# A change to a kernel

A Trainium2 kernel in raw Bass. Each change is traced through the code before it is run; then its result is given, and at the end why.

## The inputs

From the reference program:

~~~python
D_MODEL = 1024
BATCH = 1
SEQ = 512
DEPTH = 2
EPS = 1e-6
GRID_W = 64
POOL_WINDOWS = (2, 4, 8, 16)
N_POOL_GROUPS = 4
POOL_GROUP_DIM = D_MODEL // 8
POOL_DIM = N_POOL_GROUPS * POOL_GROUP_DIM
ATT_HEADS = 8
ATT_KV_HEADS = 2
ATT_HEAD_DIM = D_MODEL // 16
ATT_Q_DIM = ATT_HEADS * ATT_HEAD_DIM
ATT_KV_DIM = ATT_KV_HEADS * ATT_HEAD_DIM
Q_BLOCK = 128
ROPE_THETA = 10000.0
EVEN_IN_DIM = POOL_DIM + ATT_Q_DIM + 2 * ATT_KV_DIM
EVEN_MIX_DIM = POOL_DIM + ATT_Q_DIM
MLSTM_HEADS = 8
MLSTM_QK_DIM = D_MODEL // 16
MLSTM_V_DIM = D_MODEL // 8
MLSTM_QK_WIDTH = MLSTM_HEADS * MLSTM_QK_DIM
MLSTM_V_WIDTH = MLSTM_HEADS * MLSTM_V_DIM
N_GATES = 4 * MLSTM_HEADS
ODD_IN_DIM = 2 * MLSTM_QK_WIDTH + 2 * MLSTM_V_WIDTH + N_GATES
CONV_K = 5
CHUNK = 128
FFN_HIDDEN = -(-8 * D_MODEL // (3 * 256)) * 256
DEPTH_2 = 1
CHUNK_2 = 64
N_MEM = 256
MEM_HEADS = 4
MEM_HEAD_DIM = D_MODEL // MEM_HEADS
MIX_WIDTH = D_MODEL
HG_WIDTH = MIX_WIDTH // 2
HG_HEADS = 4
SB_HEADS = 8
SB_BLOCK = 128
def setup_inputs(seed=0):
    out = dict(first_inputs(seed))
    for name, value in second_inputs(seed + 1).items():
        if name != "x":
            out[name + "_2"] = value
    return out
def setup_inputs(seed=0):
    import zlib
    import numpy as np
    out = dict(_drawn_inputs(seed))
    spreads = {}
    factors = {'ev_b_pool': 4.911,
     'ev_q_gain': 8.0,
     'ev_k_gain': 8.0,
     'od_conv_b': 8.0,
     'ffn1_norm_2': 8.0,
     'mix_norm_2': 4.08,
     'hg_gnorm_2': 8.0,
     'sb_gnorm_2': 45.242,
     'mem_q_norm_2': 8.0,
     'mem_kv_norm_2': 8.0,
     'ffn2_norm_2': 25.141}
    for name, (base, spread) in spreads.items():
        noise = np.random.default_rng([zlib.crc32(name.encode()), seed]).standard_normal(out[name].shape)
        drawn = base * np.exp(spread * noise) if base else spread * noise
        out[name] = __import__('jax').numpy.asarray(drawn.astype(out[name].dtype))
    for name, factor in factors.items():
        out[name] = (out[name] * factor).astype(out[name].dtype)
    return out
~~~

## The kernel

This version passes the check below. Parts that the changes do not touch are left out, as marked.

~~~python
from contextlib import ExitStack, contextmanager
import numpy as np
import concourse.bass as bass
from concourse import mybir
ALU = mybir.AluOpType
ACT = mybir.ActivationFunctionType
AX = mybir.AxisListType
F32 = mybir.dt.float32
F32R = mybir.dt.float32r
I32 = mybir.dt.int32
P = 128
D = 1024
S = 512
KC = D // P
TB = S // P
FF = 2816
FB = FF // P
N_MEM = 256
# ... lines 19 to 22 left out
ADA_UNITS = 2 * 3 * KC
# ... lines 24 to 54 left out
LEVELS = 7
MIX_TABLES = (LEVELS + 1) * P + S
class Steps:
    def __init__(self, eng, sem):
        self.eng, self.sem, self.n, self.loop = eng, sem, 0, 0
    def add(self, ins):
        ins.then_inc(self.sem, 1)
        self.n += 1
    def settle(self):
        self.eng.wait_ge(self.sem, self.loop + self.n)
    def link(self, ins):
        self.add(ins)
        self.settle()
def program(nc, xT, memT, stream, params, tables, even_tables, mix_tables, w_pool, outT):
    ctx = ExitStack()
    with ctx:
# ... lines 71 to 77 left out
        h_hi = place("h_hi", [P, KC, S], F32R)
        h_lo = place("h_lo", [P, KC, S], F32R)
# ... lines 80 to 87 left out
        small = place("small", [P, 512])
# ... lines 89 to 92 left out
        def area(start, *shape):
            n = int(np.prod(shape))
            assert start + n <= WORK, (start, shape)
            v = work[:, start:start + n]
            if len(shape) == 2:
                v = v.rearrange("p (a b) -> p a b", a=shape[0])
            if len(shape) == 3:
                v = v.rearrange("p (a b c) -> p a b c", a=shape[0], b=shape[1])
            return v
# ... lines 102 to 105 left out
        bank = ctx.enter_context(nc.psum_tensor("bank", [P, 8, 512], F32))
# ... lines 107 to 111 left out
        ident, ones = table("ident"), table("ones")
        eps = col("eps")
        sems = {}
        def sem(name):
            assert name not in sems, name
            sems[name] = ctx.enter_context(nc.semaphore(name))
            return sems[name]
        setup_loaded = sem("setup_loaded")
        even_loaded = sem("even_loaded")
        mix_loaded = sem("mix_loaded")
        mem_loaded = sem("mem_loaded")
# ... lines 123 to 125 left out
        lo_split = sem("lo_split")
        unit_used = sem("unit_used")
        x_ready = sem("x_ready")
        stored = sem("stored")
        def slot(m):
            return m % 2
        def split_hi(act, m, i=0):
            act.wait_ge(landed[slot(m)], 16 * ((ADA_UNITS + m) // 2 + 1) + 16 * i)
            if m >= 2:
                act.wait_ge(unit_used, m - 1 + 2 * i)
            nc.scalar.activation(w_hi[:, slot(m), :], raw[:, slot(m), :], ACT.Copy).then_inc(hi_split, 1)
        def split_lo(dve, m, i=0):
            dve.wait_ge(hi_split, m + 1 + 2 * i)
            nc.vector.tensor_tensor(w_lo[:, slot(m), :], raw[:, slot(m), :], w_hi[:, slot(m), :],
                                    ALU.subtract).then_inc(lo_split, 1)
        def split_next_hi(act, m, i=0):
            if m + 2 < n_units:
                split_hi(act, m + 2, i)
        def split_next_lo(dve, m, i=0):
            if m + 2 < n_units:
                split_lo(dve, m + 2, i)
        def three_passes(out, stationary, moving, first, last):
            nc.tensor.matmul(out, stationary[0], moving[0], start=first, stop=False)
            nc.tensor.matmul(out, stationary[0], moving[1], start=False, stop=False)
            return nc.tensor.matmul(out, stationary[1], moving[0], start=False, stop=last)
        def unit_cols(m):
            return [w[:, slot(m), :].rearrange("p (k n) -> p k n", k=KC) for w in (w_hi, w_lo)]
        def features(pe, m, block, out, wait_chunk=None, src=None, i=0):
            hh, hl = src or (h_hi, h_lo)
            wh, wl = unit_cols(m)
            c0 = block * P
            for k in range(KC):
                if wait_chunk:
                    wait_chunk(pe, k)
# ... lines 160 to 165 stand in the diff
            for t in range(blocks):
                r = slice(t * P, t * P + P)
                for k in range(KC):
                    last = three_passes(out[:, t, :], (hh[:, k, r], hl[:, k, r]),
                                        (wh[:, k, c0:c0 + n], wl[:, k, c0:c0 + n]), k == 0, k == KC - 1)
            return last
        def two_banks(m, blocks=TB, n=256):
            b = 2 * slot(m)
            return bank[:, b:b + 2, :].rearrange("p a n -> p (a n)")[:, 0:blocks * n].rearrange(
                "p (t n) -> p t n", t=blocks)
        class Conditioning:
# ... lines 177 to 185 left out
            def vector(self, dve, st):
                dve.wait_ge(setup_loaded, 48)
                dve.wait_ge(self.silu_done, 1)
                def pair_of_thirds(i, first):
                    for r in range(2):
                        for k in range(KC):
# ... lines 192 to 198 left out
                            else:
                                dve.wait_ge(ada_used, n + 2 * KC * i)
                                ins = nc.vector.scalar_tensor_tensor(self.acc[:, r, :], raw[:, n % 2, :],
# ... lines 202 to 214 left out
            def tensor(self, pe):
                pe.wait_ge(setup_loaded, 48)
                for q in range(6):
                    pe.wait_ge(ada_used, KC * (q + 1))
                    for b in range(16):
                        last = nc.tensor.matmul(bank[:, 0, 16 * q + b:16 * q + b + 1],
                                                self.acc[:, q % 2, b * P:b * P + P], ones[:, 0:1],
                                                start=True, stop=True)
                    last.then_inc(self.summed, 1)
# ... lines 224 to 252 stand in the diff
                for k in range(KC):
# ... lines 254 to 288 stand in the diff
                    dve.wait_ge(unit_used, m + 1)
                    for b in range(2):
# ... lines 291 to 306 stand in the diff
        gated = sem("gated")
        g_hi_done = sem("g_hi_done")
        g_ready = sem("g_ready")
        down_block = sem("down_block")
        class FeedForward:
            silu, gu = area(2 * FB * S, 2, S), area(2 * FB * S + 2 * S, 2, S)
            def __init__(self, name, gate, norm):
                self.m0, self.gate, self.norm = FIRST_UNIT[name], gate, norm
                self.md = self.m0 + FB
                self.j0 = FB * ffns[0]
                self.f = ffns[0]
# ... lines 318 to 323 stand in the diff
                    act.wait_ge(unit_used, m + 1 + 2 * i)
                    nc.scalar.activation(self.silu[:, r, :], bank[:, b, :], ACT.Silu).then_inc(silu_done, 1)
                    act.wait_ge(gated, self.j0 + r + 1 + 2 * i)
                    nc.scalar.activation(g_hi[:, bass.ds(2 * i + r, 1), :], self.gu[:, r:r + 1, :],
                                         ACT.Copy).then_inc(g_hi_done, 1)
                    split_next_hi(act, m, i)
                with act.Fori(0, FB // 2) as i:
                    block(0, i)
                    block(1, i)
                def rows(d, i):
                    act.wait_ge(unit_used, self.md + d + 1 + 2 * i)
                    split_next_hi(act, self.md + d, i)
                rows(0, 0)
                with act.Fori(0, 4) as i:
# ... lines 338 to 344 stand in the diff
                    dve.wait_ge(silu_done, self.j0 + r + 1 + 2 * i)
                    nc.vector.tensor_tensor(self.gu[:, r, :], self.silu[:, r, :], bank[:, b + 1, :],
                                            ALU.mult).then_inc(gated, 1)
                    dve.wait_ge(g_hi_done, self.j0 + r + 1 + 2 * i)
                    nc.vector.tensor_tensor(g_lo[:, bass.ds(2 * i + r, 1), :], self.gu[:, r:r + 1, :],
                                            g_hi[:, bass.ds(2 * i + r, 1), :], ALU.subtract).then_inc(g_ready, 1)
                    split_next_lo(dve, m, i)
                with dve.Fori(0, FB // 2) as i:
                    block(0, i)
                    block(1, i)
                split_next_lo(dve, self.md)
# ... lines 356 to 361 stand in the diff
                    else:
# ... lines 363 to 379 stand in the diff
                with pe.Fori(1, FB // 2) as i:
                    block(0, i)
                    block(1, i)
                def rows(d, i, first=False, end=False):
                    m = self.md + d
# ... lines 385 to 393 stand in the diff
                                            (g_hi[:, c, :], g_lo[:, c, :]), first and k == 0, end and k == 1)
# ... lines 395 to 402 stand in the diff
                rows(9, 0)
                rows(10, 0, end=True)
        tails = [0]
        tail_cols = 0
        class ToFeatures:
            def __init__(self, name, rows, first, n, group=None, squares=None, gate=None, gain=None, banks=(4, 5),
                         ready=None):
                self.rows, self.first, self.n, self.group, self.squares = rows, first, n, group, squares
                self.gate, self.gain, self.banks, self.ready = gate, gain, banks, ready
                self.count = TB * n * P // group if group else 0
                self.sq = sem(name + "_sq")
                self.ss = sem(name + "_ss")
                self.root = sem(name + "_root")
                self.rows_ready = sem(name + "_rows_ready")
                self.turned = sem(name + "_turned")
                self.hi = sem(name + "_hi")
                self.lo = sem(name + "_lo")
                self.sums, self.roots, self.inv = (small[:, a:a + self.count] for a in (0, 64, 128))
# ... lines 421 to 424 left out
            def scalar_norm(self, act):
                if self.group:
                    self.ready(act)
                    nc.scalar.activation(self.squares, self.flat(self.rows), ACT.Square).then_inc(self.sq, 1)
                    act.wait_ge(self.ss, 1)
                    nc.scalar.activation(self.roots, self.sums, ACT.Sqrt, bias=eps,
                                         scale=1.0 / self.group).then_inc(self.root, 1)
            def vector_norm(self, dve, st):
                if self.group:
                    dve.wait_ge(self.sq, 1)
                    nc.vector.tensor_reduce(self.sums, self.squares.rearrange("p (a g) -> p a g", g=self.group),
                                            AX.X, ALU.add).then_inc(self.ss, 1)
                    dve.wait_ge(self.root, 1)
# ... lines 438 to 456 left out
            def vector(self, dve, st):
                self.vector_norm(dve, st)
                for b in range(self.n):
# ... lines 460 to 462 left out
                    if self.gain:
                        ins = nc.vector.scalar_tensor_tensor(out, src, self.gain(b), hi, ALU.mult, ALU.subtract)
                    else:
                        ins = nc.vector.tensor_tensor(out, src, hi, ALU.subtract)
# ... lines 467 to 479 left out
            def wait_chunk(self, eng, k):
                if self.first <= k < self.first + self.n:
                    eng.wait_ge(self.lo, k - self.first + 1)
        class Softmax:
            def __init__(self, name, n, keys, scale, scores, values, out, n_out, p, pt, ready):
                self.n, self.keys, self.scale, self.scores, self.values, self.out = n, keys, scale, scores, values, out
                self.n_out, self.p, self.pt, self.ready = n_out, p, pt, ready
                (self.scored, self.max_done, self.p_done, self.turned, self.pt_done, self.summed,
                 self.out_done) = (sem(name + s) for s in ("_scored", "_max_done", "_p_done", "_turned", "_pt_done",
                                                           "_summed", "_out_done"))
                self.mx, self.nm, self.rs, self.rc = (small[:, 192 + 32 * a:224 + 32 * a] for a in range(4))
# ... lines 491 to 550 left out
        class Even:
# ... lines 552 to 559 left out
            sq = area(11264, 5, S)
            qn = area(13824, 5, S)
            counts, cos, sin, wp = (area(16384, 4, S), area(18432, S), area(18944, S), area(19456, 4, P))
            inv, t = area(19968, S), area(20480, 2, S)
            p, pt = area(21504, 2, S), area(22528, 2, S)
            out = area(23552, TB, 4 * P)
            def __init__(self, norm):
# ... lines 567 to 574 left out
                def scores(s):
                    head, t = s // TB, s % TB
                    b, half = head // 2, slice(64 * (head % 2), 64 * (head % 2) + 64)
                    return [(self.qk[half, b, t * P:t * P + P], self.qk[half, 4, :])]
                def values(s, k):
                    half = 64 * ((s // TB) % 2)
# ... lines 581 to 588 left out
            def wait_chunk(self, eng, k):
                if k < 4:
                    eng.wait_ge(self.mix_lo, k + 1)
                else:
                    self.tail.wait_chunk(eng, k)
            def scalar(self, act, st):
# ... lines 595 to 612 left out
                nc.scalar.activation(self.sq.rearrange("p a n -> p (a n)"), self.qk.rearrange("p a n -> p (a n)"),
                                     ACT.Square).then_inc(self.sq_done, 1)
                act.wait_ge(self.ms_mm, 1)
                nc.scalar.activation(self.t[0:16, 0, :], bank[0:16, 4, :], ACT.Sqrt, bias=par[0:16, PCOL["eps"]:PCOL["eps"] + 1],
                                     scale=1.0 / 64).then_inc(self.rooted, 1)
                for g in range(4):
                    act.wait_ge(self.pool_out, g + 1)
                    nc.scalar.activation(h_hi[:, g, :], self.mixed[:, g, :], ACT.Copy).then_inc(self.mix_hi, 1)
                self.softmax.scalar(act, st)
                self.tail.scalar(act, st)
            def vector(self, dve, st):
                for u in range(5):
                    if u == 1:
                        dve.wait_ge(unit_used, self.m0 + 1)
# ... lines 627 to 647 left out
                nc.vector.reciprocal(self.inv[0:16, :], self.t[0:16, 0, :]).then_inc(self.inv_done, 1)
# ... lines 649 to 675 left out
            def tensor(self, pe):
                for u in range(5):
                    m, b = self.m0 + u, 2 * slot(self.m0 + u)
                    pe.wait_ge(lo_split, m + 1)
                    if u >= 2:
# ... lines 681 to 690 stand in the diff
                pair = table("pair_rows")
                for b in range(5):
                    last = nc.tensor.matmul(bank[0:16, 4, :], pair[:, 15 - 2 * b:31 - 2 * b], self.sq[:, b, :],
                                            start=(b == 0), stop=(b == 4))
# ... lines 695 to 700 left out
                pe.wait_ge(self.inv_done, 1)
                def spread(b):
                    if b >= 2:
                        pe.wait_ge(self.normed, b - 1)
                    rows = table("pair_spread")[0:16, b * P:b * P + P]
# ... lines 706 to 719 left out
        class Mlstm:
            R, H, PAD = 40, 8, 4
# ... lines 722 to 730 left out
            md = area(21568, 2, S)
            m = area(22592, S)
            acc = area(23104, 2, S)
            def __init__(self, norm):
                self.norm, self.m0 = norm, FIRST_UNIT["odd_in"]
                (self.s_evac, self.s_sel, self.s_abs, self.s_ln, self.s_em, self.s_em_in, self.s_cols_mm, self.s_cols,
                 self.s_conv, self.s_silu, self.s_scored, self.s_spread, self.s_masked, self.s_weights, self.s_se,
                 self.s_summed, self.s_out) = (
                    sem("mlstm_" + n) for n in ("evac", "sel", "abs", "ln", "em", "em_in", "cols_mm", "cols", "conv",
                                                "silu", "scored", "spread", "masked", "weights", "se", "summed",
                                                "out"))
                self.tail = ToFeatures("mlstm_rows", self.out, 0, 8, group=P, squares=self.squares, gate=self.o,
                                       gain=lambda b: col("head_gain", b), banks=(0, 1),
                                       ready=lambda act: act.wait_ge(self.s_out, 2 * self.H))
                self.gcol, self.emcol = small[:, 320:480], small[:, 160:320]
            def span(self, d, a):
                return (a * P, S) if d == 0 else (0, (a + 1) * P)
            def wait_chunk(self, eng, k):
                self.tail.wait_chunk(eng, k)
            def scalar(self, act, st):
                R = self.R
                for u in range(13):
# ... lines 753 to 772 left out
                    if u == 2:
                        act.wait_ge(self.s_abs, 1)
                        st.link(nc.scalar.activation(self.ex[0:R, :], self.ab[0:R, :], ACT.Exp, scale=-1.0))
                        nc.scalar.activation(self.ln[0:R, :], self.ex[0:R, :], ACT.Ln, bias=1.0).then_inc(self.s_ln, 1)
# ... lines 777 to 779 left out
                    if u == 7:
                        for c in range(8):
                            act.wait_ge(self.s_conv, c + 1)
                            nc.scalar.activation(self.qk[:, c, :], self.acc_of(c), ACT.Silu,
                                                 bias=col("conv_b", c)).then_inc(self.s_silu, 1)
                act.wait_ge(self.s_cols, 1)
                for q in range(2 * self.H):
# ... lines 787 to 791 left out
                    for a in range(TB):
                        lo, hi = self.span(d, a)
                        seg = self.e[:, q % 2, self.SEG[d][a]:self.SEG[d][a] + hi - lo]
                        bias = self.gcol[:, a * R + r:a * R + r + 1]
                        at_ = a * P - lo
                        ins = nc.scalar.activation(seg[:, at_:at_ + P], self.md[:, q % 2, a * P:a * P + P], ACT.Exp,
                                                   bias=bias, scale=-1.0)
                        if hi - lo > P:
                            st.add(ins)
                            rest = (P, hi - lo) if d == 0 else (0, hi - lo - P)
                            ins = nc.scalar.activation(seg[:, rest[0]:rest[1]],
                                                       bank[:, 4 + q % 2, lo + rest[0]:lo + rest[1]], ACT.Exp,
                                                       bias=bias, scale=-1.0)
# ... lines 805 to 811 left out
            def vector(self, dve, st):
                R = self.R
                rows = (slice(0, 8), slice(32, 40))
                for u in range(13):
# ... lines 816 to 850 left out
                    if 1 <= u < 5:
                        dve.wait_ge(self.s_evac, u + 1)
                        for c in (2 * u - 2, 2 * u - 1):
                            acc = self.acc_of(c)
                            for j in range(5):
# ... lines 856 to 859 left out
                                else:
                                    ins = nc.vector.scalar_tensor_tensor(acc, src, w, acc, ALU.mult, ALU.add)
# ... lines 862 to 984 left out
        class Hgrn:
# ... lines 986 to 996 left out
            def __init__(self, norm):
                self.norm, self.m0 = norm, FIRST_UNIT["mix_in"]
                (self.s_evac, self.s_f, self.s_lf, self.s_b, self.s_diff, self.s_e, self.s_kq, self.s_mm, self.s_cp,
                 self.s_summed, self.s_out, self.s_lb) = (
                    sem("hgrn_" + n) for n in ("evac", "f", "lf", "b", "diff", "e", "kq", "mm", "cp", "summed", "out",
                                               "lb"))
                self.tail = ToFeatures("hgrn_rows", self.out, 0, 4, group=P, squares=self.squares, gate=self.gate,
                                       gain=lambda b: col("hg_gnorm", b), banks=(0, 1),
                                       ready=lambda act: act.wait_ge(self.s_out, self.H))
                self.lb, self.one_lb = small[:, 192:196], small[:, 196:200]
                self.lbt = small[:, 200:224]
                self.tot01 = small[:, 224:228]
            def scalar(self, act, st):
# ... lines 1010 to 1030 left out
                for h in range(self.H):
                    bh = self.b[:, h, :]
                    for l in range(self.STEPS):
# ... lines 1034 to 1051 left out
                        for t, (sign, bias) in enumerate(parts):
                            ins = nc.scalar.activation(e[:, t * P:t * P + P], bh[:, t * P:t * P + P], ACT.Exp,
                                                       bias=bias, scale=sign)
# ... lines 1055 to 1066 left out
            def vector(self, dve, st):
# ... lines 1068 to 1078 left out
                dve.wait_ge(mix_loaded, 16)
# ... lines 1080 to 1132 left out
            def keep(self, dve, g):
# ... lines 1134 to 1144 left out
                if l < LEVELS:
                    dve.wait_ge(self.s_cp, h * (self.STEPS + 1) + l + 1)
                    nc.vector.copy_predicated(near, self.masks[:, l:l + 1, :].bitcast(I32).to_broadcast([P, TB, P]),
                                              src.rearrange("p (a t) -> p a t", a=TB)).then_inc(self.s_cp, 1)
                elif l == LEVELS:
                    nc.vector.tensor_copy(far[:, 0:256], src[:, 0:256]).then_inc(self.s_cp, 1)
                else:
                    nc.vector.tensor_copy(far[:, 256:768], src).then_inc(self.s_cp, 1)
            def tensor(self, pe):
                for u in range(14):
                    m, b = self.m0 + u, 2 * slot(self.m0 + u)
# ... lines 1156 to 1163 stand in the diff
                    last.then_inc(unit_used, 1)
                pe.wait_ge(self.s_evac, 14)
                for g in range(self.H * self.STEPS):
                    h, l = g // self.STEPS, g % self.STEPS
# ... lines 1168 to 1209 left out
        class Stick:
# ... lines 1211 to 1218 left out
            def __init__(self, hgrn):
                self.hg = hgrn
                (self.s_z, self.s_abs, self.s_ln, self.s_l, self.s_suf, self.s_x, self.s_nx, self.s_a, self.s_o,
                 self.s_out) = (sem("stick_" + n) for n in ("z", "abs", "ln", "l", "suf", "x", "nx", "a", "o", "out"))
                self.squares = area(6144 + 2048, 2048)
                self.tail = ToFeatures("stick_rows", self.out, 4, 4, group=64, squares=self.squares,
                                       gain=lambda b: col("sb_gnorm", b), banks=(0, 1),
                                       ready=lambda act: act.wait_ge(self.s_out, self.H))
# ... lines 1227 to 1230 left out
            def wait_chunk(self, eng, k):
                self.hg.tail.wait_chunk(eng, k)
                self.tail.wait_chunk(eng, k)
            def tensor(self, pe):
                pe.wait_ge(self.hg.tail.lo, 4)
                for i in range(self.H + 2):
                    h = i
                    if h < self.H:
                        half = slice(64 * (h % 2), 64 * (h % 2) + 64)
# ... lines 1240 to 1271 left out
            def vector(self, dve, st):
                for i in range(self.H + 1):
# ... lines 1274 to 1284 left out
                    if h >= 0:
# ... lines 1286 to 1292 left out
                        for a in range(TB):
                            ins = nc.vector.tensor_tensor(z[:, self.diag(a)], z[:, self.diag(a)], table("neg_strict"),
# ... lines 1295 to 1300 left out
                    if h < self.H:
# ... lines 1302 to 1304 left out
                        for a in range(TB):
                            ins = nc.vector.tensor_tensor(l[:, self.diag(a)], l[:, self.diag(a)], table("strict"),
# ... lines 1307 to 1312 left out
            def scalar(self, act, st):
                for i in range(self.H + 2):
                    h = i
                    if h < self.H:
# ... lines 1317 to 1319 left out
                        nc.scalar.activation(e, e, ACT.Ln, bias=1.0).then_inc(self.s_ln, 1)
# ... lines 1321 to 1326 left out
                        act.wait_ge(self.s_o, h + 1)
                        nc.scalar.activation(self.out[:, :, h * 64:h * 64 + 64],
                                             bank[:, 6 + h % 2, 0:256].rearrange("p (t n) -> p t n", t=TB),
                                             ACT.Copy).then_inc(self.s_out, 1)
# ... lines 1331 to 1336 stand in the diff
            def scalar(self, act, st):
                self.hg.scalar(act, st)
                self.hg.tail.scalar(act, st)
                self.sb.scalar(act, st)
# ... lines 1341 to 1347 left out
        class Memory:
            HEADS = 4
            mt, sq, t = area(8192, KC, N_MEM), area(10240, KC, N_MEM), area(12288, KC, N_MEM)
# ... lines 1351 to 1354 left out
            root, rstd = area(23552, N_MEM), area(23808, N_MEM)
            def __init__(self, norm):
                self.norm, self.m0 = norm, FIRST_UNIT["mem_kv"]
                (self.s_sq, self.s_ms, self.s_root, self.s_scaled, self.s_hi, self.s_lo, self.s_evac) = (
                    sem("mem_" + n) for n in ("sq", "ms", "root", "scaled", "hi", "lo", "evac"))
                def scores(s):
                    h, t = s // TB, s % TB
                    return [(self.q[:, 2 * h + c, t * P:t * P + P], self.kt[:, 2 * h + c, :]) for c in range(2)]
                def values(s, k):
                    h = s // TB
                    return self.v[:, k, 256 * h:256 * h + 256]
                def out(s):
                    h, t = s // TB, s % TB
                    return self.out[:, t, 256 * h:256 * h + 256]
                self.softmax = Softmax("mem", self.HEADS * TB, N_MEM, 256 ** -0.5, scores, values, out, 256, self.p,
                                       self.pt, lambda pe: pe.wait_ge(self.s_evac, 12))
                self.tail = ToFeatures("mem_rows", self.out, 0, KC,
                                       ready=lambda pe: pe.wait_ge(self.softmax.out_done, self.HEADS * TB))
                self.wait_chunk = self.tail.wait_chunk
            def scalar(self, act, st):
                act.wait_ge(mem_loaded, 16)
                nc.scalar.activation(self.sq.rearrange("p a n -> p (a n)"), self.mt.rearrange("p a n -> p (a n)"),
                                     ACT.Square).then_inc(self.s_sq, 1)
                act.wait_ge(self.s_ms, 1)
                nc.scalar.activation(self.root, bank[:, 5, 0:N_MEM], ACT.Sqrt, bias=eps, scale=1.0 / D).then_inc(
# ... lines 1380 to 1397 left out
            def vector(self, dve, st):
                dve.wait_ge(mem_loaded, 16)
# ... lines 1400 to 1412 left out
            def tensor(self, pe):
# ... lines 1414 to 1419 left out
                for u in range(12):
                    m, b = self.m0 + u, 2 * slot(self.m0 + u)
                    pe.wait_ge(lo_split, m + 1)
                    if u >= 2:
                        pe.wait_ge(self.s_evac, u - 1)
                    if u < 4:
                        features(pe, m, 0, bank[:, b, 0:N_MEM], src=(mem_hi, mem_lo))
# ... lines 1427 to 1434 stand in the diff
                self.tail.tensor(pe)
        def shift_of(layer, part):
            return lambda k: mod[:, 48 * layer + 8 * part + k:48 * layer + 8 * part + k + 1]
        def scale_of(layer, part):
            return lambda k: mod1[:, 48 * layer + 8 * part + k:48 * layer + 8 * part + k + 1]
        def gain_of(name):
            return lambda k: col(name, k)
        def constant(name):
            return lambda k: col(name)
        DOWN, OUT = 0, 4
        stages = [Conditioning()]
        def add(stage):
            stages.append(stage)
# ... lines 1448 to 1475 stand in the diff
            for dst, src in ((par, params), (tab, tables)):
                sp.dma_start(dst[:, :], src[:, :]).then_inc(setup_loaded, 16)
            sp.dma_start(x[:, :, :], xT[:, :, :]).then_inc(setup_loaded, 16)
            def load(n, at_unit, r):
                sp.dma_start(raw[:, r, :], stream[at_unit, :, :].rearrange("o p n -> p (o n)")).then_inc(landed[r], 16)
            for n in range(2):
                load(n, slice(n, n + 1), n)
            with sp.Fori(1, ADA_UNITS // 2) as i:
                for r in range(2):
                    sp.wait_ge(ada_used, 2 * i + r - 1)
                    load(r, bass.ds(2 * i + r, 1), r)
            for m in range(2):
                sp.wait_ge(ada_used, ADA_UNITS - 1 + m)
                load(m, slice(ADA_UNITS + m, ADA_UNITS + m + 1), m)
            with sp.Fori(1, n_units // 2) as i:
# ... lines 1491 to 1496 stand in the diff
            sp.wait_ge(stored, 16 * KC)
        @block.gpsimd
        def _(pool):
# ... lines 1500 to 1509 stand in the diff
            for stage in stages:
                stage.scalar(act, st)
        @block.vector
        def _(dve):
            st = Steps(dve, sem("dve_steps"))
            for stage in stages:
                stage.vector(dve, st)
# ... lines 1517 to 1530 left out
def build_stream(i):
# ... lines 1532 to 1534 left out
    even = np.concatenate([w[:, 0:512], heads, w[:, 1024:]], axis=1)
    wo = i["ev_w_out"][0]
    even_out = np.concatenate([wo[0:512], wo[512:].reshape(2, 4, 64, D).transpose(1, 0, 2, 3).reshape(512, D)], axis=0)
    w = i["od_w_in"][0]
    gates = np.concatenate([w[:, 3072:], np.zeros((D, 224), w.dtype)], axis=1)
    odd = np.concatenate([gates, w[:, 0:3072]], axis=1)
    w = i["w_in_2"][0]
    q, f, rest = w[:, 0:512], w[:, 512:1024], w[:, 1024:]
    mix = np.concatenate([f, q, rest], axis=1)
# ... lines 1544 to 1571 left out
def build_tables():
# ... lines 1573 to 1592 left out
    even = np.concatenate([np.tile(np.concatenate(counts)[None, :], (P, 1)), np.cos(ang), sign * np.sin(ang)], axis=1)
# ... lines 1594 to 1599 left out
    mix = np.concatenate([np.asarray(m, f) for m in masks] + [run.astype(f)], axis=1)
    return tables, np.ascontiguousarray(even.astype(f)), np.ascontiguousarray(mix)
def kernel(**inputs):
# ... lines 1603 to 1605 left out
    tables, even_tables, mix_tables = build_tables()
# ... lines 1607 to 1623 left out
~~~

## The check

Each version is built for the chip and then run in the instruction-level simulator with its race detector on. The run must end, and the outputs must be finite and agree with the reference within bounds. A version can fail by a data race, a semaphore race, a deadlock, NaN or inf, wrong values, a read of memory that it has not written, or a refusal by the build. The simulator fills memory that was never written with NaN and refuses most reads of bytes that still belong to an earlier tile.

## Change 1, to the kernel above

~~~diff
--- before.py
+++ after.py
@@ -160,6 +160,15 @@
                 last = three_passes(out, (wh[:, k, c0:c0 + P], wl[:, k, c0:c0 + P]), (hh[:, k, :], hl[:, k, :]),
                                     k == 0, k == KC - 1)
             return last
+        def both_features(pe, m, out, wait_chunk):
+            wh, wl = unit_cols(m)
+            for k in range(KC):
+                wait_chunk(pe, k)
+                for b in range(2):
+                    r = slice(b * P, b * P + P)
+                    last = three_passes(out[:, b, :], (wh[:, k, r], wl[:, k, r]), (h_hi[:, k, :], h_lo[:, k, :]),
+                                        k == 0, k == KC - 1)
+            return last
         def tokens(pe, m, out, blocks=TB, c0=0, n=256, src=None):
             hh, hl = src or (h_hi, h_lo)
             wh, wl = unit_cols(m)
@@ -224,29 +233,46 @@
         norms = [0]
         updates = [0]
         sq_done = sem("sq_done")
+        sq_added = sem("sq_added")
         ms_done = sem("ms_done")
         root_done = sem("root_done")
+        inv_done = sem("inv_done")
+        row_done = sem("row_done")
         scaled = sem("scaled")
         h_hi_done = sem("h_hi_done")
         h_ready = sem("h_ready")
         class Norm:
-            def __init__(self, scale, shift, free_bank, final=False, root_at=24576):
+            ROW = 6
+            root, inv = small[:, 480:480 + TB], small[:, 484:484 + TB]
+            def __init__(self, scale, shift, free_bank, before=None, final=False):
                 self.n, self.scale, self.shift, self.bank, self.final = norms[0], scale, shift, free_bank, final
                 self.version = updates[0]
+                self.late = before.last_unit if before else None
+                if before:
+                    before.after = self
                 norms[0] += 1
                 self.sq, self.t = area(0, KC, S), area(4096, KC, S)
-                self.root, self.rstd = area(root_at, S), area(root_at + S, S)
             def wait_x(self, eng, k):
                 if self.version:
                     eng.wait_ge(x_ready, KC * (self.version - 1) + k + 1)
             def wait_chunk(self, eng, k):
                 eng.wait_ge(h_ready, KC * self.n + k + 1)
+            def square(self, act, k):
+                self.wait_x(act, k)
+                nc.scalar.activation(self.sq[:, k, :], x[:, k, :], ACT.Square).then_inc(sq_done, 1)
+            def gpsimd(self, pool):
+                for k in range(1, KC - 1):
+                    pool.wait_ge(sq_done, KC * self.n + k + 1)
+                    if k > 1:
+                        pool.wait_ge(sq_added, (KC - 2) * self.n + k - 1)
+                    nc.gpsimd.tensor_tensor(self.sq[:, 0, :], self.sq[:, 0, :], self.sq[:, k, :],
+                                            ALU.add).then_inc(sq_added, 1)
             def scalar(self, act, st):
-                for k in range(KC):
-                    self.wait_x(act, k)
-                    nc.scalar.activation(self.sq[:, k, :], x[:, k, :], ACT.Square).then_inc(sq_done, 1)
+                if self.late is None:
+                    for k in range(KC):
+                        self.square(act, k)
                 act.wait_ge(ms_done, self.n + 1)
-                nc.scalar.activation(self.root[:, :], bank[:, self.bank, :], ACT.Sqrt, bias=eps,
+                nc.scalar.activation(self.root, bank[:, self.bank, 0:TB], ACT.Sqrt, bias=eps,
                                      scale=1.0 / D).then_inc(root_done, 1)
                 if self.final:
                     return
@@ -254,35 +280,51 @@
                     act.wait_ge(scaled, KC * self.n + k + 1)
                     nc.scalar.activation(h_hi[:, k, :], self.t[:, k, :], ACT.Identity,
                                          bias=self.shift(k)).then_inc(h_hi_done, 1)
+                    if k == 2 and self.late is not None:
+                        split_next_hi(act, self.late)
             def vector(self, dve, st):
-                self.wait_x(dve, KC - 1)
                 dve.wait_ge(root_done, self.n + 1)
-                st.link(nc.vector.reciprocal(self.rstd[:, :], self.root[:, :]))
+                nc.vector.reciprocal(self.inv, self.root).then_inc(inv_done, 1)
                 def low(k):
                     dve.wait_ge(h_hi_done, KC * self.n + k + 1)
                     nc.vector.scalar_tensor_tensor(h_lo[:, k, :], self.t[:, k, :], self.shift(k), h_hi[:, k, :],
                                                    ALU.add, ALU.subtract).then_inc(h_ready, 1)
+                self.wait_x(dve, KC - 1)
+                dve.wait_ge(row_done, self.n + 1)
                 for k in range(KC):
-                    nc.vector.scalar_tensor_tensor(self.t[:, k, :], x[:, k, :], self.scale(k), self.rstd[:, :],
+                    nc.vector.scalar_tensor_tensor(self.t[:, k, :], x[:, k, :], self.scale(k), bank[:, self.ROW, :],
                                                    ALU.mult, ALU.mult).then_inc(scaled, 1)
                     if k and not self.final:
                         low(k - 1)
                 if not self.final:
                     low(KC - 1)
+                    if self.late is not None:
+                        split_next_lo(dve, self.late)
             def tensor(self, pe):
-                for k in range(KC):
-                    pe.wait_ge(sq_done, KC * self.n + k + 1)
-                    last = nc.tensor.matmul(bank[:, self.bank, :], ones[:, :], self.sq[:, k, :],
-                                            start=(k == 0), stop=(k == KC - 1))
+                pe.wait_ge(sq_added, (KC - 2) * (self.n + 1))
+                pe.wait_ge(sq_done, KC * (self.n + 1))
+                for t in range(TB):
+                    for k in (0, KC - 1):
+                        last = nc.tensor.matmul(bank[:, self.bank, t:t + 1], self.sq[:, k, t * P:t * P + P],
+                                                ones[:, 0:1], start=(k == 0), stop=(k > 0))
                 last.then_inc(ms_done, 1)
+                pe.wait_ge(inv_done, self.n + 1)
+                for t in range(TB):
+                    last = nc.tensor.matmul(bank[:, self.ROW, t * P:t * P + P],
+                                            self.inv[:, t:t + 1].to_broadcast([P, P]), ident, start=True, stop=True)
+                last.then_inc(row_done, 1)
         class Project:
             def __init__(self, name, gate, wait_chunk):
                 self.m0, self.gate, self.wait_chunk = FIRST_UNIT[name], gate, wait_chunk
                 self.base = KC * updates[0]
                 updates[0] += 1
+                self.last_unit, self.after = self.m0 + 3, None
             def scalar(self, act, st):
                 for u in range(4):
-                    split_next_hi(act, self.m0 + u)
+                    if u < 3:
+                        split_next_hi(act, self.m0 + u)
+                    for b in range(2):
+                        self.after.square(act, 2 * u + b)
             def vector(self, dve, st):
                 for u in range(4):
                     m = self.m0 + u
@@ -291,16 +333,19 @@
                         o = 2 * u + b
                         nc.vector.scalar_tensor_tensor(x[:, o, :], bank[:, 2 * slot(m) + b, :], self.gate(o),
                                                        x[:, o, :], ALU.mult, ALU.add).then_inc(x_ready, 1)
-                    split_next_lo(dve, m)
+                    if u < 3:
+                        split_next_lo(dve, m)
             def tensor(self, pe):
                 for u in range(4):
                     m = self.m0 + u
                     pe.wait_ge(lo_split, m + 1)
                     if u >= 2:
                         pe.wait_ge(x_ready, self.base + 2 * (u - 1))
-                    for b in range(2):
-                        last = features(pe, m, b, bank[:, 2 * slot(m) + b, :],
-                                        self.wait_chunk if u == 0 and b == 0 else None)
+                    if u == 0:
+                        last = both_features(pe, m, bank[:, 2 * slot(m):2 * slot(m) + 2, :], self.wait_chunk)
+                    else:
+                        for b in range(2):
+                            last = features(pe, m, b, bank[:, 2 * slot(m) + b, :])
                     last.then_inc(unit_used, 1)
         ffns = [0]
         silu_done = sem("silu_done")
@@ -318,6 +363,7 @@
                 ffns[0] += 1
                 self.base = KC * updates[0]
                 updates[0] += 1
+                self.last_unit, self.after = self.md + 10, None
             def scalar(self, act, st):
                 def block(r, i):
                     m, b = self.m0 + r, 2 * slot(self.m0 + r)
@@ -338,7 +384,8 @@
                     rows(1, i)
                     rows(2, i)
                 rows(9, 0)
-                rows(10, 0)
+                for k in range(KC):
+                    self.after.square(act, k)
             def vector(self, dve, st):
                 def block(r, i):
                     m, b = self.m0 + r, 2 * slot(self.m0 + r)
@@ -356,6 +403,7 @@
                 with dve.Fori(0, 4) as i:
                     split_next_lo(dve, self.md + 1, i)
                     split_next_lo(dve, self.md + 2, i)
+                split_next_lo(dve, self.md + 9)
                 for o in range(KC):
                     if o < KC - 1:
                         dve.wait_ge(down_block, (KC - 1) * self.f + o + 1)
@@ -363,17 +411,17 @@
                         dve.wait_ge(unit_used, self.md + 11)
                     nc.vector.scalar_tensor_tensor(x[:, o, :], bank[:, o, :], self.gate(o), x[:, o, :],
                                                    ALU.mult, ALU.add).then_inc(x_ready, 1)
-                split_next_lo(dve, self.md + 9)
-                split_next_lo(dve, self.md + 10)
             def tensor(self, pe):
                 def block(r, i, first=False):
                     m = self.m0 + r
                     pe.wait_ge(lo_split, m + 1 + 2 * i)
                     if not first:
                         pe.wait_ge(gated, self.j0 + r - 1 + 2 * i)
-                    for b in range(2):
-                        last = features(pe, m, b, bank[:, 2 * slot(m) + b, :],
-                                        self.norm.wait_chunk if first and r == 0 and b == 0 else None)
+                    if first and r == 0:
+                        last = both_features(pe, m, bank[:, 2 * slot(m):2 * slot(m) + 2, :], self.norm.wait_chunk)
+                    else:
+                        for b in range(2):
+                            last = features(pe, m, b, bank[:, 2 * slot(m) + b, :])
                     last.then_inc(unit_used, 1)
                 block(0, 0, True)
                 block(1, 0, True)
@@ -385,9 +433,15 @@
                     wh, wl = (w[:, slot(m), :].rearrange("p (k n) -> p k n", k=2) for w in (w_hi, w_lo))
                     pe.wait_ge(lo_split, m + 1 + 2 * i)
                     order = [(k, o) for k in range(2) for o in range(KC)]
+                    if first:
+                        order = [(k, o) for k in range(2) for o in (4, 5, 6, 7, 0, 1, 2, 3)]
                     if end:
                         order = [(k, o) for o in range(KC) for k in range(2)]
                     for k, o in order:
+                        if first and k == 0 and o == 0:
+                            pe.wait_ge(gated, self.j0 + FB - 1)
+                        if first and k == 0 and o == 2:
+                            pe.wait_ge(gated, self.j0 + FB)
                         c = bass.ds(2 * d + k + 4 * i, 1)
                         r = slice(o * P, o * P + P)
                         last = three_passes(bank[:, o, :], (wh[:, k, r], wl[:, k, r]),
@@ -395,8 +449,9 @@
                         if end and k == 1 and o < KC - 1:
                             last.then_inc(down_block, 1)
                     last.then_inc(unit_used, 1)
+                pe.wait_ge(g_ready, self.j0 + 2)
+                rows(0, 0, first=True)
                 pe.wait_ge(g_ready, self.j0 + FB)
-                rows(0, 0, first=True)
                 with pe.Fori(0, 4) as i:
                     rows(1, i)
                     rows(2, i)
@@ -681,10 +736,13 @@
                         pe.wait_ge(self.evac, 2 * (u - 1))
                     elif u == 0:
                         pe.wait_ge(Conditioning.mod_done, 1)
-                    features(pe, m, 0, bank[:, b, :], self.norm.wait_chunk if u == 0 else None)
-                    if u < 4:
+                    if u == 0:
+                        last = both_features(pe, m, bank[:, b:b + 2, :], self.norm.wait_chunk)
+                    else:
+                        features(pe, m, 0, bank[:, b, :])
+                    if 0 < u < 4:
                         last = features(pe, m, 1, bank[:, b + 1, :])
-                    else:
+                    elif u == 4:
                         last = tokens(pe, m, bank[:, b + 1, :].rearrange("p (t n) -> p t n", t=TB), c0=P, n=P)
                     last.then_inc(unit_used, 1)
                 pe.wait_ge(self.sq_done, 1)
@@ -1156,8 +1214,10 @@
                     pe.wait_ge(lo_split, m + 1)
                     if u >= 2:
                         pe.wait_ge(self.s_evac, u - 1)
-                    if u // 2 in (0, 1, 4, 5):
-                        features(pe, m, 0, bank[:, b, :], self.norm.wait_chunk if u == 0 else None)
+                    if u == 0:
+                        last = both_features(pe, m, bank[:, b:b + 2, :], self.norm.wait_chunk)
+                    elif u // 2 in (0, 1, 4, 5):
+                        features(pe, m, 0, bank[:, b, :])
                         last = features(pe, m, 1, bank[:, b + 1, :])
                     else:
                         last = tokens(pe, m, two_banks(m))
@@ -1331,6 +1391,7 @@
                 self.tail.scalar(act, st)
         class Mix:
             def __init__(self, norm):
+                self.norm = norm
                 self.hg = Hgrn(norm)
                 self.sb = Stick(self.hg)
                 self.wait_chunk = self.sb.wait_chunk
@@ -1427,8 +1488,10 @@
                         last = features(pe, m, 1, bank[:, b + 1, 0:N_MEM], src=(mem_hi, mem_lo))
                     elif u < 8:
                         last = tokens(pe, m, two_banks(m, MB), blocks=MB, src=(mem_hi, mem_lo))
+                    elif u == 8:
+                        last = both_features(pe, m, bank[:, b:b + 2, :], self.norm.wait_chunk)
                     else:
-                        features(pe, m, 0, bank[:, b, :], self.norm.wait_chunk if u == 8 else None)
+                        features(pe, m, 0, bank[:, b, :])
                         last = features(pe, m, 1, bank[:, b + 1, :])
                     last.then_inc(unit_used, 1)
                 self.softmax.tensor(pe)
@@ -1448,28 +1511,28 @@
             return stage
         norm = add(Norm(scale_of(0, 1), shift_of(0, 0), OUT))
         even = add(Even(norm))
-        add(Project("even_out", shift_of(0, 2), even.wait_chunk))
-        norm = add(Norm(scale_of(0, 4), shift_of(0, 3), OUT))
-        add(FeedForward("ffn0", shift_of(0, 5), norm))
-        norm = add(Norm(scale_of(1, 1), shift_of(1, 0), DOWN))
+        last = add(Project("even_out", shift_of(0, 2), even.wait_chunk))
+        norm = add(Norm(scale_of(0, 4), shift_of(0, 3), OUT, last))
+        last = add(FeedForward("ffn0", shift_of(0, 5), norm))
+        norm = add(Norm(scale_of(1, 1), shift_of(1, 0), DOWN, last))
         odd = add(Mlstm(norm))
-        add(Project("odd_out", shift_of(1, 2), odd.wait_chunk))
-        norm = add(Norm(scale_of(1, 4), shift_of(1, 3), OUT))
-        add(FeedForward("ffn1", shift_of(1, 5), norm))
-        norm = add(Norm(gain_of("ffn1_norm"), constant("zero"), DOWN))
-        add(FeedForward("ffn2", constant("half"), norm))
+        last = add(Project("odd_out", shift_of(1, 2), odd.wait_chunk))
+        norm = add(Norm(scale_of(1, 4), shift_of(1, 3), OUT, last))
+        last = add(FeedForward("ffn1", shift_of(1, 5), norm))
+        norm = add(Norm(gain_of("ffn1_norm"), constant("zero"), DOWN, last))
+        last = add(FeedForward("ffn2", constant("half"), norm))
         mix_tables_free = KC * updates[0]
-        norm = add(Norm(gain_of("mix_norm"), constant("zero"), DOWN, root_at=22528))
+        norm = add(Norm(gain_of("mix_norm"), constant("zero"), DOWN, last))
         mix = add(Mix(norm))
-        add(Project("mix_out", constant("one"), mix.wait_chunk))
+        last = add(Project("mix_out", constant("one"), mix.wait_chunk))
         mem_free = KC * updates[0]
-        norm = add(Norm(gain_of("mem_q_norm"), constant("zero"), OUT))
+        norm = add(Norm(gain_of("mem_q_norm"), constant("zero"), OUT, last))
         memory = add(Memory(norm))
-        add(Project("mem_out", constant("one"), memory.wait_chunk))
-        norm = add(Norm(gain_of("ffn2_norm"), constant("zero"), OUT))
-        add(FeedForward("ffn3", constant("half"), norm))
+        last = add(Project("mem_out", constant("one"), memory.wait_chunk))
+        norm = add(Norm(gain_of("ffn2_norm"), constant("zero"), OUT, last))
+        last = add(FeedForward("ffn3", constant("half"), norm))
+        final = add(Norm(gain_of("final_norm"), constant("zero"), DOWN, last, final=True))
         n_units = N_UNITS
-        final = add(Norm(gain_of("final_norm"), constant("zero"), DOWN, final=True))
         block = ctx.enter_context(nc.Block())
         @block.sync
         def _(sp):
@@ -1491,6 +1554,9 @@
                 for r in range(2):
                     sp.wait_ge(lo_split, 2 * i + r - 1)
                     load(r, bass.ds(2 * i + (ADA_UNITS + r), 1), r)
+            if n_units % 2:
+                sp.wait_ge(lo_split, n_units - 2)
+                load(0, slice(ADA_UNITS + n_units - 1, ADA_UNITS + n_units), 0)
             for k in range(KC):
                 sp.wait_ge(scaled, KC * final.n + k + 1)
                 sp.dma_start(outT[:, k, :], final.t[:, k, :]).then_inc(stored, 16)
@@ -1500,10 +1566,15 @@
             pool.dma_start(area(16384, 4 * S), even_tables[:, 0:4 * S]).then_inc(even_loaded, 16)
             pool.dma_start(area(18432, 2 * S), even_tables[:, 4 * S:6 * S]).then_inc(even_loaded, 16)
             pool.dma_start(area(19456, 4 * P), w_pool[:, :]).then_inc(even_loaded, 16)
-            pool.wait_ge(x_ready, mix_tables_free)
-            pool.dma_start(area(24064, MIX_TABLES), mix_tables[:, :]).then_inc(mix_loaded, 16)
-            pool.wait_ge(x_ready, mem_free)
-            pool.dma_start(area(8192, KC * N_MEM), memT[:, :]).then_inc(mem_loaded, 16)
+            for stage in stages:
+                if stage.__class__ is Norm:
+                    stage.gpsimd(pool)
+                if stage is mix.norm:
+                    pool.wait_ge(x_ready, mix_tables_free)
+                    pool.dma_start(area(24064, MIX_TABLES), mix_tables[:, :]).then_inc(mix_loaded, 16)
+                if stage is memory.norm:
+                    pool.wait_ge(x_ready, mem_free)
+                    pool.dma_start(area(8192, KC * N_MEM), memT[:, :]).then_inc(mem_loaded, 16)
         @block.scalar
         def _(act):
             st = Steps(act, sem("act_steps"))
~~~

### Trace

1. Hunks in order.
- `both_features`: runs both column blocks of a unit into two banks, waiting once per chunk k.
- Norm: squares split off as `square`; a GpSimd sum of chunks 1..6 into `sq[:, 0]`; `root`/`inv` in `small[480:488]`; PE reduces into columns 0..3 of `self.bank` and broadcasts into bank 6 (`ROW`); new semaphores `sq_added`, `inv_done`, `row_done`; the last unit's split moves into the Norm (`late`).
- Project: squares interleaved, split for u=3 moved out, unit 0 uses `both_features`.
- FeedForward: squares after `rows(9, 0)`, `split_next_lo(md + 9)` moved ahead of the x updates, `md + 10` moved to the Norm; first down unit waits `g_ready` j0+2, with a new bank order and two `gated` waits.
- Even, Hgrn, Memory: unit with `wait_chunk` uses `both_features`. Mix gains `norm`.
- Stage list passes `last`; `final` is created earlier. Sync gets a load for an odd unit count. Pool interleaves norm sums and two DMAs.

2. `both_features`: at k=0 it starts banks b and b+1, and at k=7 it stops both. The open groups lie in different banks, so neither `start` clears the other's bits. Every chunk is waited for before its first use. For Project unit 0 the banks are `2*slot(m)` and the next, never beyond 3. That is sound.

3. Do early squares overwrite live work data? `sq` is area 0..4096. In a Project, `square(0)` waits for x_ready of chunk 0, which follows `unit_used` of unit 0, which follows all eight chunk waits, so the tails have been consumed. In FeedForward, x_ready follows PE's `down_block`, issued during rows(10). By the printed indices that unit reads g chunks 20 and 21; chunks 0..7 were read earlier, and PE matmuls complete in order. Where g_hi lies is left out, but no printed access conflicts.

4. GpSimd sum, n=0: k=1 waits `sq_done` 2, so sq[0] and sq[1] are written; k=2 waits `sq_done` 3 and `sq_added` 1; k=6 waits 7 and 5. PE waits `sq_added` 6 and `sq_done` 8. For n=1 the figures are 12 and 16. Both operands are fp32 in SBUF, legal for GpSimd, and each in-place add waits for the previous add. Chunk 7 and the summed chunk 0 are the two that PE adds: the total is right.

5. PE reduction: stationary `sq[:, k, tP:tP+P]`, moving `ones[:, 0:1]`, gives token sums on partitions. Each column's group closes before the next starts; clearing bits does not clear data. The broadcast matmul gives sum over k of inv[k,t]*ident[k,n] = inv[n], the same on all rows, which is the wanted row. `scalar_tensor_tensor` then takes one tensor from SBUF and one from PSUM: legal.

6. The removed `st.link(reciprocal)`: does DVE still see its earlier writes to `mod1`? `inv_done` follows the reciprocal, PE waits for it, and DVE waits for `row_done`. The round trip covers what the link covered. `small[480:488]` lies beyond `gcol` (320:480) and the softmax columns (up to 320). Bank 6 is read by DVE until `scaled`; the next stage starts in other banks and reaches bank 6 only after later work.

7. Late split after a Project with last unit L: u=2 splits L+1, the Norm splits L+2. `split_hi(L+2)` needs `unit_used` L+1, true after the Project. The raw load of L+2 needs `lo_split` L+1, given earlier. In the FeedForward, DVE's `split_next_lo(md + 9)` waits for hi of md+11; ACT issues it after `unit_used` md+10, which rows(9) gives. PE's rows(10) needs lo of md+10, made in the loop. No circle. The final Norm returns early, and its L+2 is past the last unit.

8. First down unit. Question: are banks 0..3 free when PE restarts them? PE waits for `lo_split` md+1 and `g_ready` j0+2, then writes banks 4..7. It then waits:
`if first and k == 0 and o == 0: pe.wait_ge(gated, self.j0 + FB - 1)` and for o == 2, `gated` j0+FB. Count 21 means block 20 has been multiplied, 22 means block 21. This assumes block 20 holds banks 0,1 and block 21 holds banks 2,3.

9. The bank of a block is `b = 2 * slot(self.m0 + r)`, so it depends on m0's parity. The FIRST_UNIT table is left out, but the counts are printed: Even runs `range(5)` from its m0, and Project runs 4. The late splitting (L+2 belongs to the next stage's second unit) needs units to be contiguous, and the stream starts with unit 0 at ADA_UNITS. Thus even_in is 0..4, even_out 5..8, ffn0 m0=9, odd. Slot(9)=1: r=0 uses banks 2,3 and r=1 uses banks 0,1. Block 21 (r=1, i=10) is in banks 0,1.

10. Follow ffn0, j0=0. PE finishes block 21 into banks 0,1 and raises `unit_used` to 31. ACT must now read bank 0 for Silu; DVE must then read bank 1 and raise `gated` to 22. PE enters rows(0). `lo_split` for md=31 comes from DVE's `split_next_lo` of block 20, ahead of DVE's block 21 multiply. At o=0 it needs only `gated` 21, satisfied by block 20. It writes `bank[:, 0, :]` with start=True, then bank 1, with nothing ordering these after ACT's read of bank 0 or DVE's read of bank 1. The wait for 22 comes only at o=2, protecting banks 2,3, which were already free. The old wait `g_ready` j0+FB covered this, and now stands after rows(0).

11. The twelve matmuls into banks 4..7 give delay, not order. The PSUM page of the Trainium skill says two engines on one bank and quadrant must be semaphore guarded. ffn1 starts at 42+13+4=59, also odd, so it repeats there; ffn2 starts at 92, even, and is sound.

12. Remaining: total units 192 by the same counting, so the odd load is not taken. Pool waits x_ready before both DMAs, after that norm's sums; neither blocks a norm it precedes.

13. Weighing: step 10 is a missing order on every schedule, in PSUM banks 0 and 1 of ffn0. Wrong values could follow from overwritten gate/up results, but the unordered access would be met first. Nothing earlier was found to refuse or hang. The remaining doubt is the unseen FIRST_UNIT table. The forecast is a data race.

Verdict before the run: it fails with a data race (chance of passing: 7 in 100).

### Result

The version failed with a data race.

~~~text
PsumBankConflict: PSUM bank conflict (core 0): Activation READ(bank) and the earlier PE WRITE(bank) both use PSUM bank 0, partitions 0-31, and nothing orders them: the earlier instruction is PE instruction #2018 and engine Activation is only synchronized with PE instructions through #2003.
Prior Instruction I-5938 :  PE Matmult out=[dt.float32@bank_set:[[4096, 128], [1, 512]]] in=[dt.float32r@g_hi_62_set:[[11264, 128], [1, 512]], dt.float32r@w_lo_54_set+2048:[[4096, 128], [1, 128]]] start_tensor_calc=False stop_tensor_calc=False tile_size=(128, 128) tile_position=(0, 0) 
Current Instruction I-658 : ACT Activation wait:S[unit_used]>=R[Activation_tmp_655] out=[dt.float32@work_61_set+23040:[[25600, 128], [1, 512]]] in=[dt.float32@bank_set:[[4096, 128], [1, 512]], 0, 1, 0] func=ActivationFunctionType.Silu  update:S[silu_done]++1
~~~

## Trying a fix

Step 10 found it: PE #2018 is the third pass of `rows(0)` into bank 0, unordered with ACT's Silu, synchronized only through #2003. The repair must visit block 20's banks, `2 * slot(self.m0)`, before block 21's, each behind its `gated` count; this keeps the early start.

~~~diff
--- before.py
+++ after.py
@@ -435,11 +435,12 @@
                     order = [(k, o) for k in range(2) for o in range(KC)]
                     if first:
-                        order = [(k, o) for k in range(2) for o in (4, 5, 6, 7, 0, 1, 2, 3)]
+                        b = 2 * slot(self.m0)
+                        order = [(k, o) for k in range(2) for o in (4, 5, 6, 7, b, b + 1, 2 - b, 3 - b)]
                     if end:
                         order = [(k, o) for o in range(KC) for k in range(2)]
                     for k, o in order:
-                        if first and k == 0 and o == 0:
+                        if first and k == 0 and o == b:
                             pe.wait_ge(gated, self.j0 + FB - 1)
-                        if first and k == 0 and o == 2:
+                        if first and k == 0 and o == 2 - b:
                             pe.wait_ge(gated, self.j0 + FB)
                         c = bass.ds(2 * d + k + 4 * i, 1)
~~~

With odd `m0`, PE takes banks 2 and 3 after `gated` j0+21 and banks 0 and 1 after j0+22; even `m0` keeps its order. DVE raises `gated` after `silu_done`, so one wait covers ACT's and DVE's reads. No wait, count or buffer is added, and each bank still starts at k 0. The remaining risk is a later fault in stages the first run never reached, with many lines left out; a pass is likely. Chance of passing: 85 in 100.

The patched version passed the check.

The run confirms that the order holds in the simulator; the patched version was not run on a chip. The patch cures the fault: `b` gives block 20's pair for either parity, and each pair has its own `gated` count. It gives up nothing of the early start. Waiting for `self.j0 + FB` before bank 0 in the old order would also be sound, but would lose the overlap on block 20's pair.

## Why change 1 failed

The PSUM page of the Trainium skill decides the case: two engines that share a bank and quadrant need a semaphore between them. Before the change, `g_ready` at `self.j0 + FB` stood ahead of `rows(0, 0, first=True)`, so every gate/up bank had been read before PE restarted it.

On a chip an overlap there raises `PSUM_COLLISION`, and an early write destroys gate results. Chip timing was not run.

The trace in hindsight. The forecast was right. Steps 9 and 10 decided it, and they hold.

Step 9 inferred the unit offsets, because the `FIRST_UNIT` table is left out. The message settles the odd parity: its Silu output at `work_61_set+23040` is 22528 + 512, so r=1, and it reads bank 0. The twelve matmuls of step 11 match the message's count: 12 + 3 = 15, from #2003 to #2018. Step 11 stops at ffn2. By the same counting ffn3 starts at 159, odd, so the fault would repeat there as well.

The patched version keeps the printed code that steps 2 to 7 and 12 closed, so those doubts ended well in the simulator.

To carry over. When one late wait is split into per-bank waits so that work can start early, derive each bank's last reader from the code's own slot formula, for both parities of the starting unit, and compare it with the semaphore count placed before that bank's first write.
